# A change to a kernel

A Trainium2 kernel in raw Bass. Each change is traced through the code before it is run; then its result is given, and at the end why.

## The inputs

From the reference program:

~~~python
D_MODEL = 1024
BATCH = 1
SEQ = 512
DEPTH = 2
GRID_W = 64
ROPE_THETA = 500000.0
Q_BLOCK = 128
A_HEADS = 4
A_HEAD_DIM = 64
A_ROT = A_HEAD_DIM // 4
A_Q = A_HEADS * 2 * A_HEAD_DIM
A_K = A_HEADS * 2 * A_HEAD_DIM
A_V = A_HEADS * 2 * A_HEAD_DIM
B_HEADS = 8
B_NOPE = 64
B_ROPE = 32
B_V = 64
B_Q_RANK = 256
B_KV_RANK = 128
C_HEADS = 16
C_HEAD_DIM = 64
C_WIDTH = C_HEADS * C_HEAD_DIM
NA_ROWS = 8
NA_COLS = 16
N_GROUPS = 4
EXPERTS_PER_GROUP = 8
N_EXPERTS = N_GROUPS * EXPERTS_PER_GROUP
TOP_K = 2
D_EXPERT = 512
MOE_BLOCK = 128
DN_ALPHA = (2 * DEPTH) ** 0.25
DN_BETA = (8 * DEPTH) ** -0.25
LN_EPS = 1e-5
RMS_EPS = 1e-6
EVEN_IN = A_Q + A_K + A_V + B_Q_RANK + B_KV_RANK + B_ROPE
EVEN_SPLITS = (A_Q, A_Q + A_K, A_Q + A_K + A_V, A_Q + A_K + A_V + B_Q_RANK,
               A_Q + A_K + A_V + B_Q_RANK + B_KV_RANK)
EVEN_OUT = A_HEADS * 2 * A_HEAD_DIM + B_HEADS * B_V
N_EVEN = (DEPTH + 1) // 2
N_ODD = DEPTH // 2
RET_HEADS = 4
RET_DK = 128
RET_DV = 128
def setup_inputs(seed=0):
    out = dict(first_inputs(seed))
    for name, value in second_inputs(seed + 1).items():
        if name != "x":
            out[name + "_2"] = value
    return out
def setup_inputs(seed=0):
    import zlib
    import numpy as np
    out = dict(_drawn_inputs(seed))
    spreads = {}
    factors = {'even_lam_k2': 3.022,
     'even_subln_g': 4.19,
     'even_q_norm_g': 8.0,
     'even_kv_norm_g': 6.708,
     'odd_rel_bias': 8.0,
     'b_router_group': 7.7,
     'b_router_expert': 4.487,
     'norm_ffn_2': 3.04,
     'gdn_out_gain_2': 6.839,
     'lru_b_a_2': 200.0,
     'lru_b_x_2': 64.0,
     'ffn_conv_b_2': 5.498,
     'norm_final_2': 25.707,
     'lru_conv_b_2': 8.0,
     'lru_w_a_2': 3.055}
    for name, (base, spread) in spreads.items():
        noise = np.random.default_rng([zlib.crc32(name.encode()), seed]).standard_normal(out[name].shape)
        drawn = base * np.exp(spread * noise) if base else spread * noise
        out[name] = __import__('jax').numpy.asarray(drawn.astype(out[name].dtype))
    for name, factor in factors.items():
        out[name] = (out[name] * factor).astype(out[name].dtype)
    return out
~~~

## The kernel

This version passes the check below. Parts that the changes do not touch are left out, as marked.

~~~python
from contextlib import ExitStack
import math
import concourse.bass as bass
from concourse import mybir
ALU = mybir.AluOpType
ACT = mybir.ActivationFunctionType
F32 = mybir.dt.float32
F32R = mybir.dt.float32r
U32 = mybir.dt.uint32
I32 = mybir.dt.int32
AX_X = mybir.AxisListType.X
P = 128
D = 1024
S = 512
T = S // P
KD = D // P
# ... lines 17 to 27 left out
GROUPS, PER_GROUP, D_EXPERT = 4, 8, 512
EXPERTS = GROUPS * PER_GROUP
ROUTES = GROUPS + EXPERTS
TOP_K = 2
CAP = 96
KE = D_EXPERT // P
# ... lines 34 to 41 left out
LN_EPS, RMS_EPS = 1e-5, 1e-6
# ... lines 43 to 97 left out
        self.sem, self.seen = sem, {}
    def next(self, eng, k=1):
        self.seen[id(eng)] = self.seen.get(id(eng), 0) + k
        return self.seen[id(eng)]
# ... lines 102 to 119 left out
    def chunk(self, nk, width, cols, dmas=1, split=True):
# ... lines 121 to 128 left out
        self.nk, self.width, self.cols = nk, width, cols
        self.pair = slot // 2
def build(nc, a, out, stages=99):
    table, where = shape_constants()
    ctx = ExitStack()
    with ctx:
# ... lines 135 to 146 left out
        X = sb("X", [P, T, D])
        XH = sb_and_rounded("XH", [P, T, D])
        XT = sb_and_rounded("XT", [P, KD, S])
        const = sb_and_rounded("const", [P, table.shape[1]])
        lnp = sb("lnp", [P, 2, D])
# ... lines 152 to 155 left out
        st = sb("st", [P, 640])
# ... lines 157 to 171 left out
        dve_done = Signal(sem("dve_done"))
        act_done = Signal(sem("act_done"))
        pool_done = Signal(sem("pool_done"))
        sig = {}
        def signal(name):
            if name not in sig:
                sig[name] = Signal(sem(name))
            return sig[name]
# ... lines 180 to 188 left out
        U, W = {}, {}
        def plan_linear(name, n, nk=KD, width=BANK, per_chunk=T, dmas=1, split=True):
# ... lines 191 to 273 left out
        def plan_level(l):
            first = plan.take(2)
# ... lines 276 to 312 left out
        M = carve([("XE", (2, D)), ("XET", (2, KD, CAP)), ("hid", (2, D_EXPERT)), ("HT", (2, KE, CAP)), ("YE", (2, D))], 8192)
# ... lines 314 to 344 left out
        x_lo = big[:, 3 * T * D:4 * T * D].rearrange("p (t d) -> p t d", t=T)
# ... lines 346 to 365 left out
        def stat(*shape):
            n = math.prod(shape)
            v = st[:, n_stat[0]:n_stat[0] + n]
            n_stat[0] += n
            assert n_stat[0] <= 640
            if len(shape) == 2:
                v = v.rearrange("p (a b) -> p a b", a=shape[0])
            if len(shape) == 3:
                v = v.rearrange("p (a b c) -> p a b c", a=shape[0], b=shape[1])
            return v
# ... lines 376 to 379 left out
            return ap.broadcast_to(shape)
        sums, negmax, rcp = stat(64), stat(64), stat(64)
# ... lines 382 to 387 stand in the diff
        gb = stat(T, 2 * GDN_HEADS)
        beta, gg = stat(T, GDN_HEADS), stat(T, GDN_HEADS)
        sp1, sp2, sp3, sp4 = (stat(T, GDN_HEADS) for _ in range(4))
        gcol8, ge8 = stat(2, GDN_HEADS), stat(2, GDN_HEADS)
        cvec, sl1, sl2, sl3 = (stat(KD) for _ in range(4))
# ... lines 393 to 398 left out
        def slot_kn(s, nk=KD, n=BANK):
# ... lines 400 to 413 left out
        GATE, UP, DOWN = (0, 1), (2, 3), (4, 5)
        def nth_split(l, e, j, first=False, last=False):
# ... lines 416 to 447 left out
        def _(sp):
# ... lines 449 to 467 left out
            def load_experts(l):
# ... lines 469 to 498 left out
                with sp.If(overflow(sp) > 0):
                    for b in (2, 3, 6):
                        sp.wait_ge(full[b], base[b] + EXPERTS)
                    def weights(e):
                        for j, name in enumerate(("w_gate", "w_up", "w_down")):
                            nk, n = (KE, D) if j == 2 else (KD, D_EXPERT)
# ... lines 505 to 548 left out
        def _(pool):
            def power(dst, src, mul, add, ready, told):
                pool.wait_ge(signal(ready).sem, signal(ready).next(pool))
                pool.tensor_scalar(dst, src, mul, add, ALU.mult, ALU.add).then_inc(pool_done.sem, 1)
                pool.wait_ge(pool_done.sem, pool_done.next(pool))
                pool.tensor_tensor(dst, dst, k("minus_half").broadcast_to(list(dst.shape)), ALU.pow).then_inc(signal(told).sem, 1)
                pool.wait_ge(signal(told).sem, signal(told).next(pool))
# ... lines 556 to 566 stand in the diff
                    for j in range(TOP_K):
                        pool.indirect_dma_start(
# ... lines 569 to 574 stand in the diff
                    pool.indirect_dma_start(
                        M["XE"][0:CAP, e % 2, :], None, expert_rows, bass.IndirectOffsetOnAxis(ap=used[0:CAP, e:e + 1], axis=0),
                        bounds_check=EXPERTS * CAP - 1, oob_is_err=False,
                    ).then_inc(signal(f"rows_loaded{e % 2}").sem, 16)
                def scatter(e):
                    for b in (5, 6):
                        pool.wait_ge(drained[b], base[b] + e + 1)
                    pool.indirect_dma_start(
                        expert_rows, bass.IndirectOffsetOnAxis(ap=used[0:CAP, e:e + 1], axis=0), M["YE"][0:CAP, e % 2, :], None,
# ... lines 584 to 608 left out
            pool.memset(lnp[:, 0, :], 0.0).then_inc(pool_done.sem, 1)
            pool.wait_ge(pool_done.sem, pool_done.next(pool))
            pool.wait_ge(loaded[0], 16 * W["even_in"][2].loads)
            pool.dma_start(expert_rows.rearrange("(n p) d -> p n d", p=P), rep(lnp[:, 0, :], 1, EXPERTS * CAP // P)).then_inc(
# ... lines 613 to 615 left out
            pool.tensor_scalar(rstd[:, 0:T], ssq[:, 0:T], 1.0 / B_Q_RANK, RMS_EPS, ALU.mult, ALU.add).then_inc(pool_done.sem, 1)
            pool.wait_ge(pool_done.sem, pool_done.next(pool))
            pool.tensor_scalar(rstd[:, T:2 * T], ssq[:, T:2 * T], 1.0 / B_KV_RANK, RMS_EPS, ALU.mult, ALU.add).then_inc(
                pool_done.sem, 1)
            pool.wait_ge(pool_done.sem, pool_done.next(pool))
            pool.tensor_tensor(rstd[:, 0:2 * T], rstd[:, 0:2 * T], k("minus_half").broadcast_to([P, 2 * T]), ALU.pow).then_inc(
                signal("rstd_ready").sem, 1)
            pool.wait_ge(signal("rstd_ready").sem, signal("rstd_ready").next(pool))
            if on(2):
                power(rstd[:, 0:16], ssq[:, 0:16], 1.0 / 128, RMS_EPS, "a_ssq", "rstd_ready")
# ... lines 626 to 631 stand in the diff
                pool.wait_ge(signal("rows_zeroed").sem, signal("rows_zeroed").next(pool, 16))
                pool.wait_ge(signal("x_normed").sem, signal("x_normed").next(pool, T))
                norm_params(a["ln2_g"][0], a["ln2_b"][0])
                to_experts(0)
# ... lines 636 to 645 stand in the diff
                pool.wait_ge(signal("x_normed").sem, signal("x_normed").next(pool, 2 * T))
                norm_params(a["ln2_g"][1], a["ln2_b"][1])
                to_experts(1)
# ... lines 649 to 651 left out
                from_experts(1)
            def rms():
# ... lines 654 to 664 stand in the diff
                for t in range(T):
                    gd = N_["GD"][:, t, :].rearrange("p (h d) -> p h d", d=128)
# ... lines 667 to 670 left out
                    else:
                        ins.then_inc(pool_done.sem, 1)
                        pool.wait_ge(pool_done.sem, pool_done.next(pool))
                for t in range(T):
# ... lines 675 to 680 left out
                    if t < T - 1:
                        y = XH[:, t, :].rearrange("p (h d) -> p h d", d=128)
                        pool.tensor_tensor(y, y, rep(rstd[:, heads8], 2, 128), ALU.mult).then_inc(pool_done.sem, 1)
                        pool.wait_ge(pool_done.sem, pool_done.next(pool))
                        pool.tensor_tensor(XH[:, t, 0:512], XH[:, t, 0:512], N_["GR"][:, t, :], ALU.mult).then_inc(pool_done.sem, 1)
                        pool.wait_ge(pool_done.sem, pool_done.next(pool))
# ... lines 687 to 703 left out
        def _(act):
            def load(dst, src, name="small_loaded"):
                act.dma_start(dst, src).then_inc(signal(name).sem, 16)
            def transposed(name, dst=XT, gain=None, bias=None, gain_at=0):
                for i, u in enumerate(U[name]):
# ... lines 709 to 717 left out
                    else:
                        act.wait_ge(full[u.bank], u.n + 1)
                        act.activation(dst[:, i, :], ps(u)[:, :], ACT.Identity, scale=col(gain, gain_at + i), bias=col(bias, gain_at + i)).then_inc(
                            drained[u.bank], 1)
                        act.wait_ge(drained[u.bank], u.n + 1)
            def round_chunk(c):
                act.wait_ge(loaded[c.slot], 16 * c.loads)
                for ks in pieces(c):
                    act.activation(one_pass(hi(c)[:, ks, :]), raw(c)[:, ks, :], ACT.Copy).then_inc(rounded[c.pair], 1)
# ... lines 727 to 729 left out
            def rounded_T(name, gain=None, bias=None, gain_at=0):
                for i, u in enumerate(U[name]):
                    act.wait_ge(full[u.bank], u.n + 1)
                    dst = one_pass(XT[:, i, :])
                    if gain is None:
                        act.activation(dst, ps(u)[:, :], ACT.Copy).then_inc(signal("xt_rounded").sem, 1)
                    elif bias is None:
                        act.activation(dst, ps(u)[:, :], ACT.Copy, scale=col(gain, gain_at + i)).then_inc(signal("xt_rounded").sem, 1)
                    else:
                        act.activation(dst, ps(u)[:, :], ACT.Identity, scale=col(gain, gain_at + i), bias=col(bias, gain_at + i)).then_inc(signal("xt_rounded").sem, 1)
            def tiles_T(name):
                for i, u in enumerate(U[name]):
                    t, b = divmod(i, 2)
                    act.wait_ge(full[u.bank], u.n + 1)
# ... lines 744 to 749 stand in the diff
                    act.wait_ge(full[u.bank], u.n + 1)
                    act.activation(one_pass(XT[:, 4 * b:4 * b + 4, t * P:(t + 1) * P]), ps(u)[:, :].rearrange("p (k c) -> p k c", k=4), ACT.Copy).then_inc(
                        signal("xt_rounded").sem, 1)
            def linear(name, dst, n, width=BANK, ahead=1):
                for i, us in enumerate(U[name]):
# ... lines 755 to 757 left out
                    for t, u in enumerate(us):
                        act.wait_ge(full[u.bank], u.n + 1)
                        act.activation(dst[:, t, i * width:i * width + m], ps(u)[:, 0:m], ACT.Copy).then_inc(drained[u.bank], 1)
                        act.wait_ge(drained[u.bank], u.n + 1)
            def attention(name, then=None):
                c = att[name]
                u, buf, n = U[name], att[name]["buf"], att[name]["groups"] * T
                def group(g):
                    for j in range(2):
                        v = u["qk"][g][j]
                        act.wait_ge(full[v.bank], v.n + 1)
                        act.activation(buf["QKT"][0:c["width"], g % 2, j, :], ps(v)[0:c["width"], :], ACT.Copy).then_inc(
# ... lines 770 to 809 left out
            def experts(l):
# ... lines 811 to 817 left out
                def rows_T(e, half):
                    for b in range(2):
                        wait_use(full, b, e)
                        act.activation(one_pass(M["XET"][:, half, 4 * b:4 * b + 4, :].rearrange("p k c -> p (k c)")),
                                       psum[b][:, 0:4 * CAP], ACT.Copy).then_inc(signal("rows_rounded").sem, 1)
# ... lines 823 to 834 left out
                def stage(e, half, n, first=False, last=False, checked=True):
                    if not first:
                        round_half(e - 1, DOWN[0])
                    silu(e, half)
                    if not first:
                        round_half(e - 1, DOWN[1])
                    if not last:
                        round_half(e + 1, GATE[0])
                        rows_T(e + 1, 1 - half)
                        round_half(e + 1, GATE[1])
                    if not last:
                        round_half(e + 1, UP[0])
                    else:
                        for j in DOWN:
                            act.wait_ge(half_loaded[j - 4], 16 * (n0[j - 4] + EXPERTS + 1))
                            act.activation(one_pass(last_down(expert_hi, j)), last_down(expert_raw, j), ACT.Copy).then_inc(
                                signal("half_rounded").sem, 1)
                    if not first:
                        out_rows(e - 1, 1 - half, n - 1 + half, checked)
                    hidden_T(e, half)
                    if not last:
                        round_half(e + 1, UP[1])
# ... lines 857 to 885 left out
                    act.activation(unread, X[:, t, :], ACT.Square, accum_out=ssq[:, t:t + 1]).then_inc(signal("x_ssq").sem, 1)
                    act.wait_ge(signal("x_ssq").sem, signal("x_ssq").next(act))
# ... lines 888 to 940 left out
            for j, (o, w) in enumerate(((3 * A_QKV, B_Q_RANK), (3 * A_QKV + B_Q_RANK, B_KV_RANK))):
                for t in range(T):
                    ins = act.activation(E["tmp"][:, 0, 0:w], E["H"][:, t, o:o + w], ACT.Square,
                                         accum_out=ssq[:, j * T + t:j * T + t + 1])
# ... lines 945 to 955 left out
            for t in range(T):
                for j in range(2):
                    u = U["uq"][0][2 * t + j]
                    act.wait_ge(full[u.bank], u.n + 1)
                    act.activation(E["QB"][:, t, 4 * j:4 * j + 4, :], ps(u)[:, 0:4 * B_QK].rearrange("p (h d) -> p h d", h=4), ACT.Copy).then_inc(
                        drained[u.bank], 1)
                    act.wait_ge(drained[u.bank], u.n + 1)
            for t in range(T):
                for j in range(2):
# ... lines 965 to 967 left out
                    act.activation(E["KC"][:, t, 4 * j:4 * j + 4, 0:B_NOPE], kv[:, :, 0:B_NOPE], ACT.Copy).then_inc(act_done.sem, 1)
                    act.wait_ge(act_done.sem, act_done.next(act))
                    act.activation(E["VB"][:, t, 4 * j:4 * j + 4, :], kv[:, :, B_NOPE:], ACT.Copy).then_inc(drained[u.bank], 1)
# ... lines 971 to 977 left out
                tiles_T("ln10_T")
            if on(4):
# ... lines 980 to 987 stand in the diff
                attention("C", "odd_o")
                rounded_T("o1_T")
                round_chunk(W["odd_o"][1])
                tiles_T("ln11_T")
            if on(6):
                experts(1)
# ... lines 994 to 1005 stand in the diff
                    if i == 7:
                        act.wait_ge(signal("rotated").sem, signal("rotated").next(act))
                        load(N_["dret"], a["retention_decay"], "decay_loaded")
                    us = U["mix_in"][i]
# ... lines 1010 to 1017 left out
                    for t, u in enumerate(us):
                        act.wait_ge(full[u.bank], u.n + 1)
                        act.activation(dst[:, t, :], ps(u)[:, :], ACT.Silu if i in (3, 7) else ACT.Copy).then_inc(
# ... lines 1021 to 1023 left out
                act.activation(beta, gb[:, :, 0:GDN_HEADS], ACT.Tanh, scale=0.5).then_inc(act_done.sem, 1)
                act.wait_ge(act_done.sem, act_done.next(act))
                act.activation(sp1, sp1, ACT.Exp, scale=-1.0).then_inc(act_done.sem, 1)
                act.wait_ge(act_done.sem, act_done.next(act))
# ... lines 1028 to 1147 left out
        def _(pe):
# ... lines 1149 to 1160 left out
            def linear_raw(name, n, nk, width, src):
                for c, us in zip(W[name], U[name]):
                    pe.wait_ge(loaded[c.slot], 16 * c.loads)
                    w, m = raw(c), n // 2
                    for q, u in enumerate(us):
# ... lines 1166 to 1168 left out
                        for kk in range(nk):
                            ins = pe.matmul(ps(u)[:, 0:m], src[:, kk, t * P:(t + 1) * P], w[:, kk, h * m:h * m + m],
                                            start=(kk == 0), stop=(kk == nk - 1))
                        ins.then_inc(full[u.bank], 1)
            def product(dst, x_hi, x_lo, y_hi, y_lo, first, last):
                x_hi, x_lo, y_hi, y_lo = one_pass(x_hi), one_pass(x_lo), one_pass(y_hi), one_pass(y_lo)
                pe.matmul(dst, x_hi, y_hi, start=first, stop=False)
                pe.matmul(dst, x_hi, y_lo, start=False, stop=False)
                return pe.matmul(dst, x_lo, y_hi, start=False, stop=last)
# ... lines 1178 to 1189 stand in the diff
                            pe.wait_ge(split[c.pair], 2 * c.nth - 1)
                        if t == 0 and kk == c.nk // 2:
                            pe.wait_ge(split[c.pair], 2 * c.nth)
                        ins = product(ps(u)[:, 0:c.cols], XT[:, kk, t * P:(t + 1) * P], lo[:, t, kk * P:(kk + 1) * P], hi(c)[:, kk, :], raw(c)[:, kk, :],
                                      kk == 0, kk == c.nk - 1)
                    ins.then_inc(full[u.bank], 1)
            def linear_T(c, us, tiles, turned=None):
                for q, (u, m) in enumerate(zip(us, tiles)):
                    if u.n:
                        pe.wait_ge(drained[u.bank], u.n)
                    for kk in range(KD):
                        if q == 0 and turned:
                            pe.wait_ge(drained[U[turned][kk].bank], U[turned][kk].n + 1)
# ... lines 1203 to 1271 left out
            def turn_tile(name, src, t, told):
                pe.wait_ge(signal(told).sem, signal(told).next(pe))
                for b in range(2):
                    u = U[name][2 * t + b]
                    if u.n:
                        pe.wait_ge(drained[u.bank], u.n)
                    for j in range(4):
                        kk = 4 * b + j
                        ins = pe.transpose(ps(u)[:, j * P:(j + 1) * P], src[:, t, kk * P:(kk + 1) * P], ident)
                    ins.then_inc(full[u.bank], 1)
# ... lines 1282 to 1287 stand in the diff
                if t % 2 == 0 and u.n:
                    pe.wait_ge(drained[u.bank], u.n)
                for kk in range(KD):
                    ins = pe.matmul(ps(u)[:, o:o + ROUTES], XT[:, kk, t * P:(t + 1) * P], router[:, l, kk, :],
                                    start=(kk == 0), stop=(kk == KD - 1))
                if t % 2:
                    ins.then_inc(full[u.bank], 1)
# ... lines 1295 to 1301 left out
                ins = pe.matmul(ps(u)[:, 0:2 * EXPERTS], k("before"), R["M"][:, 2 * q:2 * q + 2, :].rearrange("p t e -> p (t e)"), start=False, stop=True)
                ins.then_inc(full[u.bank], 1)
            def mixer_out(name, turned, l):
                linear_chunk(W[name][0], U[name][0], turned=turned)
                c, us = W[name][1], U[name][1]
                normed = f"ln1{l}_T"
                linear_chunk(c, us, tiles=range(T - 1))
                turn_tile(normed, X, 0, "x_normed")
                linear_chunk(c, us, tiles=(T - 1,))
                turn_tile(normed, X, 1, "x_normed")
                logits(l, 0)
                turn_tile(normed, X, 2, "x_normed")
# ... lines 1314 to 1321 stand in the diff
                us = U[f"route{l}"]
                def wait_use(sems, b, e, more=0):
                    pe.wait_ge(sems[b], e + (base[b] + more))
                def rows_T(e, half, n):
                    pe.wait_ge(signal(f"rows_loaded{half}").sem, n * 16 + 16 * (1 + EXPERTS // 2 * l))
                    for b in range(2):
                        wait_use(drained, b, e)
                        for j in range(4):
                            ins = pe.transpose(psum[b][:, j * CAP:(j + 1) * CAP], M["XE"][0:CAP, half, :].rearrange("c (h p k) -> c h k p", h=2, k=4)[:, b, j, :], ident[0:CAP, 0:CAP])
                        ins.then_inc(full[b], 1)
                def up(e, half, first=False):
                    for b in range(2):
                        wait_use(drained, b, e, 1)
                    for js, b in ((GATE, 2), (UP, 3)):
                        wait_use(drained, b, e)
                        for kk in range(KD):
                            j = js[kk // 4]
                            if kk % 4 == 0:
                                pe.wait_ge(signal("half_split").sem, nth_split(l, e, j, first=first))
# ... lines 1341 to 1366 left out
                def stage(e, half, n, first=False, last=False):
                    up(e, half, first)
                    if not last:
                        rows_T(e + 1, 1 - half, n + half)
                    if not first:
                        down(e - 1, 1 - half)
                    hidden_T(e, half)
# ... lines 1374 to 1467 left out
                turn("o0_T", XH, None)
                mixer_out("even_o", "o0_T", 0)
# ... lines 1470 to 1479 stand in the diff
                    for v in us:
                        pe.wait_ge(drained[v.bank], v.n + 1)
# ... lines 1482 to 1487 left out
                turn("o1_T", XH, None)
                mixer_out("odd_o", "o1_T", 1)
# ... lines 1490 to 1499 stand in the diff
                    elif i:
                        linear_chunk(c, us)
# ... lines 1502 to 1653 left out
        def _(dve):
# ... lines 1655 to 1672 left out
            def rest_of_chunk(c):
                for i, ks in enumerate(pieces(c)):
                    w = raw(c)[:, ks, :]
                    dve.wait_ge(rounded[c.pair], 2 * c.nth - 1 + i)
                    dve.tensor_tensor(one_pass(w), w, parts(hi(c)[:, ks, :]), ALU.subtract).then_inc(split[c.pair], 1)
            def rest_of_T(name, gain=None, bias=None, gain_at=0, dst=XH):
                for i, u in enumerate(U[name]):
                    dve.wait_ge(signal("xt_rounded").sem, signal("xt_rounded").next(dve))
                    lo = dst[:, :, i * P:(i + 1) * P]
                    x = ps(u)[:, :].rearrange("p (t c) -> p t c", t=T)
                    h = parts(XT[:, i, :].rearrange("p (t c) -> p t c", t=T))
                    if gain is None:
                        dve.tensor_tensor(one_pass(lo), x, h, ALU.subtract).then_inc(drained[u.bank], 1)
                    elif bias is None:
                        dve.scalar_tensor_tensor(one_pass(lo), x, col(gain, gain_at + i), h, ALU.mult, ALU.subtract).then_inc(
                            drained[u.bank], 1)
                    else:
                        dve.tensor_scalar(lo, x, col(gain, gain_at + i), col(bias, gain_at + i), ALU.mult, ALU.add).then_inc(
                            dve_done.sem, 1)
                        dve.wait_ge(dve_done.sem, dve_done.next(dve))
                        dve.tensor_tensor(one_pass(lo), lo, h, ALU.subtract).then_inc(drained[u.bank], 1)
# ... lines 1694 to 1696 left out
            def half_stats(t, h):
                dve.bn_stats(bnst[:, t, h, :], X[:, t, h * BANK:(h + 1) * BANK]).then_inc(dve_done.sem, 1)
                dve.wait_ge(dve_done.sem, dve_done.next(dve))
# ... lines 1700 to 1711 stand in the diff
                dve.wait_ge(signal("x_normed").sem, signal("x_normed").next(dve))
            def rest_of_tile(name, t, dst):
                for b in range(2):
                    u = U[name][2 * t + b]
                    dve.wait_ge(signal("xt_rounded").sem, signal("xt_rounded").next(dve))
                    h = parts(XT[:, 4 * b:4 * b + 4, t * P:(t + 1) * P])
                    dve.tensor_tensor(one_pass(dst[:, t, b * BANK:(b + 1) * BANK].rearrange("p (k c) -> p k c", k=4)),
                                      ps(u)[:, :].rearrange("p (k c) -> p k c", k=4), h, ALU.subtract).then_inc(drained[u.bank], 1)
            def residual(name, scale, after=None, norm=False):
                for i, us in enumerate(U[name]):
                    if i == 1 and after:
                        rest_of_chunk(W[after][0])
                    for q, u in enumerate(us):
# ... lines 1725 to 1727 left out
                        dve.scalar_tensor_tensor(x, x, scale, ps(u)[:, :], ALU.mult, ALU.add).then_inc(drained[u.bank], 1)
# ... lines 1729 to 1734 left out
            def ffn_residual(l):
                for q, u in enumerate(U[f"ffn{l}_down"]):
                    t, c = divmod(q, 2)
                    dve.wait_ge(full[u.bank], u.n + 1)
                    x = X[:, t, c * BANK:(c + 1) * BANK]
                    dve.tensor_tensor(x, x, ps(u)[:, :], ALU.add).then_inc(drained[u.bank], 1)
                    dve.wait_ge(drained[u.bank], u.n + 1)
            def rms():
                for t in range(T):
                    dve.wait_ge(signal("rstd_ready").sem, signal("rstd_ready").next(dve))
                    dve.tensor_scalar(XH[:, t, :], X[:, t, :], rstd[:, t:t + 1], None, ALU.mult).then_inc(signal("xh_ready").sem, 1)
# ... lines 1746 to 1752 stand in the diff
                dve.wait_ge(signal("xh_ready").sem, signal("xh_ready").next(dve))
            def attention(name, then=None):
                c = att[name]
                u, buf, n = U[name], c["buf"], c["groups"] * T
                def bias(g):
                    for (half, b), v in u["bias"][g]:
                        dve.wait_ge(full[v.bank], v.n + 1)
                        dst = buf["bias"][half][:, :, :, :, 4 * b:4 * b + 4].rearrange("p b h s j -> p (b h s) j")
                        src = ps(v)[:, :].rearrange("p (j q) -> p q j", j=4)
                        dve.tensor_tensor(dst, src, rep(k("window")[:, 4 * b:4 * b + 4], 1, P), ALU.add).then_inc(
# ... lines 1763 to 1780 left out
                                dve.scalar_tensor_tensor(p, ps(v)[:, :], c["scale"], b, ALU.mult, ALU.add).then_inc(
                                    drained[v.bank], 1)
# ... lines 1783 to 1823 left out
            def choose(l, q):
# ... lines 1825 to 1827 left out
                logits = ps(u)[:, 0:2 * ROUTES].rearrange("p (t r) -> p t r", t=2)
# ... lines 1829 to 1861 left out
                dve.tensor_tensor(R["M"][:, ts, :], R["A"][:, ts, 0, :], R["A"][:, ts, 1, :], ALU.add).then_inc(dve_done.sem, 1)
# ... lines 1863 to 1912 left out
            def gate_weights(l):
                dve.wait_ge(signal("gexp").sem, signal("gexp").next(dve))
                dve.tensor_reduce(gsum, gdiff, AX_X, ALU.add).then_inc(dve_done.sem, 1)
                dve.wait_ge(dve_done.sem, dve_done.next(dve))
                dve.reciprocal(gw, gsum).then_inc(dve_done.sem, 1)
                dve.wait_ge(dve_done.sem, dve_done.next(dve))
                dve.wait_ge(signal("eexp").sem, signal("eexp").next(dve))
                dve.tensor_scalar(gsum, ediff, 1.0, None, ALU.add).then_inc(dve_done.sem, 1)
                dve.wait_ge(dve_done.sem, dve_done.next(dve))
                dve.reciprocal(gsum, gsum).then_inc(dve_done.sem, 1)
                dve.wait_ge(dve_done.sem, dve_done.next(dve))
                dve.tensor_tensor(wts[:, :, 0], gw, gsum, ALU.mult).then_inc(dve_done.sem, 1)
                dve.wait_ge(dve_done.sem, dve_done.next(dve))
                dve.tensor_tensor(wts[:, :, 1], wts[:, :, 0], ediff, ALU.mult).then_inc(dve_done.sem, 1)
                dve.wait_ge(dve_done.sem, dve_done.next(dve))
                dve.tensor_tensor(slotf, wts, over, ALU.mult).then_inc(dve_done.sem, 1)
                dve.wait_ge(dve_done.sem, dve_done.next(dve))
                dve.tensor_tensor(wts, wts, keep, ALU.mult).then_inc(dve_done.sem, 1)
                dve.wait_ge(dve_done.sem, dve_done.next(dve))
# ... lines 1932 to 1940 left out
            def experts(l):
# ... lines 1942 to 1949 left out
                def rest_of_half(e, j, first=False, last=False):
                    dve.wait_ge(signal("half_rounded").sem, nth_split(l, e, j, first, last))
                    dve.tensor_tensor(one_pass(expert_raw(j)), expert_raw(j), parts(expert_hi(j)), ALU.subtract).then_inc(signal("half_split").sem, 1)
                def rows_T(e, half):
                    for b in range(2):
                        dve.wait_ge(signal("rows_rounded").sem, e * 2 + (2 * EXPERTS * l + b + 1))
                        dve.tensor_tensor(one_pass(M["XET_lo"][:, half, 4 * b:4 * b + 4, :].rearrange("p k c -> p (k c)")), psum[b][:, 0:4 * CAP], parts(M["XET"][:, half, 4 * b:4 * b + 4, :].rearrange("p k c -> p (k c)")), ALU.subtract).then_inc(drained[b], 1)
                def hidden_T(e, half):
                    dve.wait_ge(signal("hidden_rounded").sem, e + (EXPERTS * l + 1))
                    dve.tensor_tensor(one_pass(M["HT_lo"][:, half, :, :].rearrange("p k c -> p (k c)")), psum[4][:, 0:KE * CAP], parts(M["HT"][:, half, :, :].rearrange("p k c -> p (k c)")), ALU.subtract).then_inc(drained[4], 1)
                def stage(e, half, first=False, last=False):
                    if not first:
                        for j in DOWN:
                            rest_of_half(e - 1, j)
                    if not last:
                        rest_of_half(e + 1, GATE[0])
                    hidden(e, half)
                    if not last:
                        rows_T(e + 1, 1 - half)
                        rest_of_half(e + 1, GATE[1])
                        rest_of_half(e + 1, UP[0])
                    else:
                        for j in DOWN:
                            dve.wait_ge(signal("half_rounded").sem, nth_split(l, e, j, last=True))
                            dve.tensor_tensor(one_pass(last_down(expert_raw, j)), last_down(expert_raw, j), parts(last_down(expert_hi, j)), ALU.subtract).then_inc(
                                signal("half_split").sem, 1)
# ... lines 1976 to 1990 stand in the diff
                stage(EXPERTS - 1, 1, last=True)
                with dve.If(overflow(dve, waits=False) > 0):
# ... lines 1993 to 1995 left out
                    dve.tensor_tensor(R["M"], R["tmp"][:, :, 0, :], R["tmp"][:, :, 1, :], ALU.add).then_inc(late_n.sem, 1)
                    dve.wait_ge(late_n.sem, late_n.next(dve))
                    with dve.Fori(0, EXPERTS) as e:
                        for t in range(T):
                            n = e * T + (t + 1)
                            dve.wait_ge(late(l, "silu"), n)
                            dve.tensor_tensor(M["lhid"], M["lhid"], psum[1][:, :], ALU.mult).then_inc(late(l, "hidden"), 1)
                            dve.wait_ge(late(l, "turned"), n)
                            dve.tensor_copy(M["lHT"].rearrange("p k c -> p (k c)"), psum[2][:, :]).then_inc(late(l, "hidden_T"), 1)
                            dve.wait_ge(late(l, "down"), n)
                            for j in range(2):
                                x = X[:, t, j * BANK:(j + 1) * BANK]
                                dve.scalar_tensor_tensor(x, psum[3 + j][:, :], R["M"][:, t, bass.ds(e, 1)], x, ALU.mult, ALU.add).then_inc(
                                    late(l, "added" if j else "half"), 1)
                    dve.wait_ge(late(l, "added"), EXPERTS * T)
# ... lines 2011 to 2023 stand in the diff
                if bias is None:
                    dve.tensor_scalar(dst, ps(u)[:, :], taps[-1], None, ALU.mult).then_inc(dve_done.sem, 1)
                    dve.wait_ge(dve_done.sem, dve_done.next(dve))
                else:
                    dve.tensor_scalar(dst, ps(u)[:, :], taps[-1], bias, ALU.mult, ALU.add).then_inc(dve_done.sem, 1)
# ... lines 2029 to 2039 left out
            def log1p(dst, e, w, ln, tmp):
                dve.tensor_scalar(tmp, w, 1.0, 1e-30, ALU.subtract, ALU.max).then_inc(dve_done.sem, 1)
# ... lines 2042 to 2059 left out
                dve.memset(G["S"], 0.0).then_inc(signal("state_ready").sem, 1)
# ... lines 2061 to 2141 left out
                    dve.tensor_tensor(G["S"], G["S"], rep(G["eg"][:, :, P - 1], 2, P), ALU.mult).then_inc(dve_done.sem, 1)
                    dve.wait_ge(dve_done.sem, dve_done.next(dve))
                    dve.tensor_tensor(G["S"], G["S"], heads(u), ALU.add).then_inc(drained[u.bank], 1)
# ... lines 2145 to 2212 left out
            dve.wait_ge(signal("rstd_ready").sem, signal("rstd_ready").next(dve))
# ... lines 2214 to 2236 left out
            if on(2):
# ... lines 2238 to 2243 left out
                dve.tensor_reduce(ssq[:, 0:16].rearrange("p (t h) -> p t h", t=T), sq.rearrange("p t (h d) -> p t h d", d=128), AX_X, ALU.add).then_inc(
                    signal("a_ssq").sem, 1)
                dve.wait_ge(signal("a_ssq").sem, signal("a_ssq").next(dve))
                dve.wait_ge(signal("rstd_ready").sem, signal("rstd_ready").next(dve))
                dve.tensor_scalar(rstd[:, 0:16], rstd[:, 0:16], 1.0 - LAMBDA_INIT, None, ALU.mult).then_inc(dve_done.sem, 1)
                dve.wait_ge(dve_done.sem, dve_done.next(dve))
                for t in range(T):
                    ov = XH[:, t, 0:512].rearrange("p (h d) -> p h d", d=128)
                    dve.tensor_tensor(ov, ov, rep(rstd[:, 4 * t:4 * t + 4], 2, 128), ALU.mult).then_inc(dve_done.sem, 1)
# ... lines 2253 to 2262 left out
                residual("even_o", ALPHA, norm=True)
            if on(4):
# ... lines 2265 to 2276 stand in the diff
                attention("C", "odd_o")
                rest_of_T("o1_T")
                rest_of_chunk(W["odd_o"][1])
                residual("odd_o", ALPHA, norm=True)
            if on(6):
# ... lines 2282 to 2297 stand in the diff
                    signal("ba_split").sem, 1)
                dve.wait_ge(signal("ba_split").sem, signal("ba_split").next(dve))
                for i in range(8):
                    if i < 7:
                        rest_of_chunk(W["mix_in"][i + 1])
                    if i == 3:
                        for us in U["mix_in"][0:2]:
# ... lines 2305 to 2374 left out
                dve.wait_ge(signal("rstd_ready").sem, signal("rstd_ready").next(dve, T))
# ... lines 2376 to 2459 left out
                    dve.wait_ge(signal("rstd_ready").sem, signal("rstd_ready").next(dve))
# ... lines 2461 to 2475 left out
~~~

## The check

Each version is built for the chip and then run in the instruction-level simulator with its race detector on. The run must end, and the outputs must be finite and agree with the reference within bounds. A version can fail by a data race, a semaphore race, a deadlock, NaN or inf, wrong values, a read of memory that it has not written, or a refusal by the build. The simulator fills memory that was never written with NaN and refuses most reads of bytes that still belong to an earlier tile.

## Change 1, to the kernel above

~~~diff
--- before.py
+++ after.py
@@ -382,6 +382,7 @@
         bnst, mv, rstd = stat(T, 2, 6), stat(T, 2), stat(32)
         ssq = stat(32)
         lam = stat(8)
+        neg_mean, scatter_mark = stat(T), stat(1)
         grp, gw, gsum, ediff = stat(T), stat(T), stat(T), stat(T)
         gdiff, ohg = stat(T, GROUPS), stat(T, GROUPS)
         ek, pos2, over, keep, slotf, wts, wtmp = (stat(T, TOP_K) for _ in range(7))
@@ -556,11 +557,11 @@
             def norm_params(g, b):
                 for i, v in enumerate((g, b)):
                     pool.dma_start(lnp[:, i, :], v.partition_broadcast(P)).then_inc(signal("ln_loaded").sem, 16)
+            def moments_rstd(t):
+                power(rstd[:, t:t + 1], ssq[:, 20 + t:21 + t], 1.0 / D, LN_EPS, "x_moments", "rstd_ready")
             def norm_rstd(t):
                 power(rstd[:, t:t + 1], mv[:, t, 1:2], 1.0, LN_EPS, "ln_stats", "rstd_ready")
             def to_experts(l):
-                pool.memset(M["XE"][0:CAP, :, :], 0.0).then_inc(pool_done.sem, 1)
-                pool.wait_ge(pool_done.sem, pool_done.next(pool))
                 for t in range(T):
                     if t % 2 == 0:
                         pool.wait_ge(signal("scatter_ready").sem, signal("scatter_ready").next(pool))
@@ -569,6 +570,10 @@
                             expert_rows, bass.IndirectOffsetOnAxis(ap=scat[:, TOP_K * t + j:TOP_K * t + j + 1], axis=0),
                             X[:, t, :], None, bounds_check=EXPERTS * CAP - 1, oob_is_err=False,
                         ).then_inc(signal("rows_sent").sem, 16)
+                pool.memset(scatter_mark, 0.0).then_inc(signal("scatter_issued").sem, 1)
+            def clear_rows():
+                pool.memset(M["XE"][0:CAP, :, :], 0.0).then_inc(pool_done.sem, 1)
+                pool.wait_ge(pool_done.sem, pool_done.next(pool))
             def rows_through(l):
                 base = U[f"moe{l}"]
                 def gather(e):
@@ -626,6 +631,7 @@
             if on(3):
                 pool.wait_ge(full[U["o0_T"][0].bank], U["o0_T"][0].n + 1)
                 norm_params(a["ln1_g"][0], a["ln1_b"][0])
+                clear_rows()
                 for t in range(T):
                     norm_rstd(t)
             if on(4):
@@ -636,10 +642,11 @@
                 rows_through(0)
                 from_experts(0)
                 for t in range(T):
-                    norm_rstd(t)
+                    moments_rstd(t)
             if on(5):
                 pool.wait_ge(full[U["o1_T"][0].bank], U["o1_T"][0].n + 1)
                 norm_params(a["ln1_g"][1], a["ln1_b"][1])
+                clear_rows()
                 for t in range(T):
                     norm_rstd(t)
             if on(6):
@@ -654,11 +661,11 @@
                 for t in range(T):
                     power(rstd[:, t:t + 1], ssq[:, t:t + 1], 1.0 / D, RMS_EPS, "x_ssq", "rstd_ready")
             if on(7):
+                moments_rstd(0)
                 for t in range(T):
-                    norm_rstd(t)
-                    if t:
-                        power(rstd[:, T + t - 1:T + t], ssq[:, t - 1:t], 1.0 / D, RMS_EPS, "x_ssq", "rstd_ready")
-                power(rstd[:, 2 * T - 1:2 * T], ssq[:, T - 1:T], 1.0 / D, RMS_EPS, "x_ssq", "rstd_ready")
+                    if t + 1 < T:
+                        moments_rstd(t + 1)
+                    power(rstd[:, T + t:T + t + 1], ssq[:, t:t + 1], 1.0 / D, RMS_EPS, "x_ssq", "rms_ready")
                 for us in [r["o"] for r in U["ret"]] + [U["mix_in"][7]]:
                     for u in us:
                         pool.wait_ge(drained[u.bank], u.n + 1)
@@ -744,6 +751,15 @@
                     act.activation(XT[:, 4 * b:4 * b + 4, t * P:(t + 1) * P], ps(u)[:, :].rearrange("p (k c) -> p k c", k=4), ACT.Copy).then_inc(
                         drained[u.bank], 1)
                     act.wait_ge(drained[u.bank], u.n + 1)
+            def moments(t):
+                act.wait_ge(signal("x_combined").sem, signal("x_combined").next(act))
+                act.activation(XH[:, t, :], X[:, t, :], ACT.Copy, accum_out=ssq[:, 16 + t:17 + t]).then_inc(act_done.sem, 1)
+                act.wait_ge(act_done.sem, act_done.next(act))
+                act.activation(neg_mean[:, t:t + 1], ssq[:, 16 + t:17 + t], ACT.Copy, scale=-1.0 / D).then_inc(act_done.sem, 1)
+                act.wait_ge(act_done.sem, act_done.next(act))
+                act.activation(XH[:, t, :], X[:, t, :], ACT.Square, bias=neg_mean[:, t:t + 1], accum_out=ssq[:, 20 + t:21 + t]).then_inc(
+                    signal("x_moments").sem, 1)
+                act.wait_ge(signal("x_moments").sem, signal("x_moments").next(act))
             def rounded_tile(name, t):
                 for b in range(2):
                     u = U[name][2 * t + b]
@@ -980,8 +996,12 @@
                 experts(0)
                 for c in W["qkv"][0:1]:
                     round_chunk(c)
+                moments(0)
+                moments(1)
                 for t in range(T):
                     rounded_tile("ln20_T", t)
+                    if t + 2 < T:
+                        moments(t + 2)
             if on(5):
                 linear("qkv", C["H"], 3 * D)
                 act.wait_ge(signal("x_normed").sem, signal("x_normed").next(act, 2 * T))
@@ -994,12 +1014,16 @@
             if on(7):
                 round_chunk(W["mix_in"][0])
                 act.wait_ge(signal("x_normed").sem, signal("x_normed").next(act, T))
+                moments(0)
+                moments(1)
                 for t in range(T):
                     act.wait_ge(signal("x_normed").sem, signal("x_normed").next(act))
                     act.activation(XH[:, t, :], X[:, t, :], ACT.Square, accum_out=ssq[:, t:t + 1]).then_inc(signal("x_ssq").sem, 1)
                     act.wait_ge(signal("x_ssq").sem, signal("x_ssq").next(act))
                     if t:
                         rounded_tile("rms0_T", t - 1)
+                    if t + 2 < T:
+                        moments(t + 2)
                 rounded_tile("rms0_T", T - 1)
                 for i in range(8):
                     round_next("mix_in", i)
@@ -1178,12 +1202,14 @@
             def linear(name, lo=XH, turned=None):
                 for i, (c, us) in enumerate(zip(W[name], U[name])):
                     linear_chunk(c, us, lo, turned if i == 0 else None)
-            def linear_chunk(c, us, lo=XH, turned=None, tiles=range(T)):
+            def linear_chunk(c, us, lo=XH, turned=None, tiles=range(T), between=None):
                 for t in tiles:
                     u = us[t]
                     if u.n:
                         pe.wait_ge(drained[u.bank], u.n)
                     for kk in range(c.nk):
+                        if between and kk == c.nk // 2:
+                            between()
                         if t == 0 and turned:
                             pe.wait_ge(drained[U[turned][kk].bank], U[turned][kk].n + 1)
                         if t == 0 and kk == 0:
@@ -1282,6 +1308,12 @@
             def turned_tile(name, t):
                 for u in U[name][2 * t:2 * t + 2]:
                     pe.wait_ge(drained[u.bank], u.n + 1)
+            def first_chunk_by_tile(name, turned, src, told, lo):
+                turn_tile(turned, src, 0, told)
+                for t in range(T):
+                    turned_tile(turned, t)
+                    linear_chunk(W[name][0], U[name][0], lo, tiles=(t,),
+                                 between=(lambda: turn_tile(turned, src, t + 1, told)) if t + 1 < T else None)
             def logits(l, t):
                 turned_tile(f"ln1{l}_T", t)
                 u, o = U[f"route{l}"][t // 2], t % 2 * ROUTES
@@ -1314,8 +1346,8 @@
                 logits(l, 1)
                 turn_tile(normed, X, 3, "x_normed")
                 logits(l, 2)
+                logits(l, 3)
                 positions(l, 0)
-                logits(l, 3)
                 positions(l, 1)
             def experts(l):
                 base = U[f"moe{l}"]
@@ -1470,10 +1502,7 @@
             if on(4):
                 experts(0)
             if on(5):
-                for t in range(T):
-                    turn_tile("ln20_T", X, t, "x_normed")
-                    turned_tile("ln20_T", t)
-                    linear_chunk(W["qkv"][0], U["qkv"][0], x_lo, tiles=(t,))
+                first_chunk_by_tile("qkv", "ln20_T", X, "x_normed", x_lo)
                 for c, us in zip(W["qkv"][1:], U["qkv"][1:]):
                     linear_chunk(c, us, x_lo)
                 for us in U["qkv"]:
@@ -1490,10 +1519,7 @@
             if on(6):
                 experts(1)
             if on(7):
-                for t in range(T):
-                    turn_tile("rms0_T", XH, t, "xh_ready")
-                    turned_tile("rms0_T", t)
-                    linear_chunk(W["mix_in"][0], U["mix_in"][0], tiles=(t,))
+                first_chunk_by_tile("mix_in", "rms0_T", XH, "xh_ready", XH)
                 for i, (c, us) in enumerate(zip(W["mix_in"], U["mix_in"])):
                     if i in (4, 5, 6):
                         linear_T(c, us, range(4))
@@ -1700,12 +1726,13 @@
             def mean_var(t):
                 dve.bn_aggr(mv[:, t, :], bnst[:, t, :, :].rearrange("p a b -> p (a b)")).then_inc(signal("ln_stats").sem, 1)
                 dve.wait_ge(signal("ln_stats").sem, signal("ln_stats").next(dve))
-            def norm_tile(t):
+            def norm_tile(t, shift=None):
                 x = X[:, t, :]
+                shift, sub = (mv[:, t, 0:1], ALU.subtract) if shift is None else (shift, ALU.add)
                 dve.wait_ge(signal("rstd_ready").sem, signal("rstd_ready").next(dve))
                 if t == 0:
                     dve.wait_ge(signal("ln_loaded").sem, signal("ln_loaded").next(dve, 32))
-                dve.scalar_tensor_tensor(x, x, mv[:, t, 0:1], lnp[:, 0, :], ALU.subtract, ALU.mult).then_inc(dve_done.sem, 1)
+                dve.scalar_tensor_tensor(x, x, shift, lnp[:, 0, :], sub, ALU.mult).then_inc(dve_done.sem, 1)
                 dve.wait_ge(dve_done.sem, dve_done.next(dve))
                 dve.scalar_tensor_tensor(x, x, rstd[:, t:t + 1], lnp[:, 1, :], ALU.mult, ALU.add).then_inc(
                     signal("x_normed").sem, 1)
@@ -1746,7 +1773,7 @@
                     dve.wait_ge(signal("xh_ready").sem, signal("xh_ready").next(dve))
             def scaled_tile(t):
                 x = XH[:, t, :]
-                dve.wait_ge(signal("rstd_ready").sem, signal("rstd_ready").next(dve))
+                dve.wait_ge(signal("rms_ready").sem, signal("rms_ready").next(dve))
                 if t == 0:
                     dve.wait_ge(signal("gain_loaded").sem, signal("gain_loaded").next(dve, 16))
                 dve.scalar_tensor_tensor(x, X[:, t, :], rstd[:, T + t:T + t + 1], gain_row, ALU.mult, ALU.mult).then_inc(signal("xh_ready").sem, 1)
@@ -1976,15 +2003,17 @@
                     hidden_T(e, half)
                     if not last:
                         rest_of_half(e + 1, UP[1])
-                for j in GATE + UP:
+                dve.wait_ge(signal("scatter_issued").sem, signal("scatter_issued").next(dve))
+                for j in GATE + UP[0:1]:
                     rest_of_half(0, j, first=True)
-                gate_weights(l)
+                rows_T(0, 0)
+                rest_of_half(0, UP[1], first=True)
+                stage(0, 0, first=True)
                 dve.wait_ge(signal("rows_sent").sem, signal("rows_sent").next(dve, 16 * T * TOP_K))
                 for t in range(T):
                     dve.tensor_scalar(X[:, t, :], X[:, t, :], ALPHA, None, ALU.mult).then_inc(dve_done.sem, 1)
                     dve.wait_ge(dve_done.sem, dve_done.next(dve))
-                rows_T(0, 0)
-                stage(0, 0, first=True)
+                gate_weights(l)
                 with dve.Fori(0, EXPERTS // 2 - 1) as i:
                     stage(i * 2 + 1, 1)
                     stage(i * 2 + 2, 0)
@@ -2011,13 +2040,11 @@
                     dve.wait_ge(late(l, "half"), EXPERTS * T)
             def combine(t):
                 dve.wait_ge(signal(f"rows_back{t}").sem, signal(f"rows_back{t}").next(dve, 16 * TOP_K))
-                for j, y in enumerate((XH[:, t, :], M["YG"][:, t, :])):
-                    dve.scalar_tensor_tensor(X[:, t, :], y, wts[:, t, j:j + 1], X[:, t, :], ALU.mult, ALU.add).then_inc(
-                        dve_done.sem, 1)
-                    dve.wait_ge(dve_done.sem, dve_done.next(dve))
-                for h in range(2):
-                    half_stats(t, h)
-                mean_var(t)
+                x = X[:, t, :]
+                dve.scalar_tensor_tensor(x, XH[:, t, :], wts[:, t, 0:1], x, ALU.mult, ALU.add).then_inc(dve_done.sem, 1)
+                dve.wait_ge(dve_done.sem, dve_done.next(dve))
+                dve.scalar_tensor_tensor(x, M["YG"][:, t, :], wts[:, t, 1:2], x, ALU.mult, ALU.add).then_inc(signal("x_combined").sem, 1)
+                dve.wait_ge(signal("x_combined").sem, signal("x_combined").next(dve))
             def conv(dst, u, taps, bias=None, told=None):
                 dve.wait_ge(full[u.bank], u.n + 1)
                 n = len(taps)
@@ -2265,12 +2292,15 @@
                 route(0)
                 experts(0)
                 rest_of_chunk(W["qkv"][0])
+                combine(0)
+                combine(1)
+                norm_tile(0, neg_mean[:, 0:1])
                 for t in range(T):
-                    combine(t)
-                    if t:
-                        rest_of_tile("ln20_T", t - 1, x_lo)
-                    norm_tile(t)
-                rest_of_tile("ln20_T", T - 1, x_lo)
+                    if t + 2 < T:
+                        combine(t + 2)
+                    rest_of_tile("ln20_T", t, x_lo)
+                    if t + 1 < T:
+                        norm_tile(t + 1, neg_mean[:, t + 1:t + 2])
             if on(5):
                 for c in W["qkv"][1:]:
                     rest_of_chunk(c)
@@ -2282,16 +2312,19 @@
                 route(1)
                 experts(1)
                 rest_of_chunk(W["mix_in"][0])
+                combine(0)
+                combine(1)
+                norm_tile(0, neg_mean[:, 0:1])
+                combine(2)
+                scaled_tile(0)
                 for t in range(T):
-                    combine(t)
-                    norm_tile(t)
-                    if t:
-                        scaled_tile(t - 1)
-                    if t > 1:
-                        rest_of_tile("rms0_T", t - 2, XH)
-                scaled_tile(T - 1)
-                for t in (T - 2, T - 1):
+                    if t + 1 < T:
+                        norm_tile(t + 1, neg_mean[:, t + 1:t + 2])
                     rest_of_tile("rms0_T", t, XH)
+                    if t + 3 < T:
+                        combine(t + 3)
+                    if t + 1 < T:
+                        scaled_tile(t + 1)
             if on(7):
                 cut(ba_hi, ba_w[:, :, :])
                 dve.tensor_tensor(one_pass(ba_w[:, :, :]), ba_w[:, :, :], parts(ba_hi), ALU.subtract).then_inc(
~~~

### Trace

1. Hunks in order.
- `stat`: adds `neg_mean` (4 columns) and `scatter_mark` (1).
- Pool: adds `moments_rstd`; the `M["XE"]` memset becomes `clear_rows`, called in on(3) and on(5); a memset now increments `scatter_issued`.
- Pool on(4) and on(7): wait on `x_moments`; the RMS power now tells `rms_ready`.
- Act: `moments` writes `XH[:, t]`, `ssq` 16..23 and `neg_mean`.
- PE: `between` and `first_chunk_by_tile`; `logits(l, 3)` goes ahead of `positions(l, 0)`.
- DVE: `norm_tile` shift, `scaled_tile` wait, start of `experts`, `combine`, and the tile loops of on(4) and on(7).

2. Does `st` hold 5 more columns? Printed: 192 + 48 + 8 + 32 + 32 + 8 = 320; new 5; 16 + 32 + 56 = 104, giving 429. With 4 GDN heads, 32 + 32 + 64 + 16 + 32 = 176 more, giving 605 of 640. Lines 393 to 398 are left out and may add some. The columns up to `cvec` leave 35.

3. Arithmetic and operands. `moments(t)` sums X into `ssq[16+t]`, scales by -1/D into `neg_mean`, then takes Square with that bias, accumulating into `ssq[20+t]`. Power with 1/D and LN_EPS gives (var + eps)^-0.5. `norm_tile` with ALU.add computes (x - mean)·gain, then ·rstd + bias. Bias is a [P,1] SBUF operand and scale an immediate, the forms the Trainium skill gives for ACTIVATE in "ScalarE: Activation LUTs". Every same-engine read-after-write there has a wait: `act_done` after the sum and after the scale. The values match LayerNorm.

4. Who may touch `XH[:, t]` when `moments(t)` dumps into it? `combine(t)` waits `rows_back{t}`, reads XH, waits, and only its second op increments `x_combined`. Act waits for count t+1 in layer 0 and T+t+1 in layer 1. So gather, DVE read and Act write are chained. In on(7), `moments(t)` precedes the x_ssq Square on Act with its own waits; `scaled_tile(t)` waits `rms_ready`, which follows `x_ssq`. The order holds.

5. X and the statistics. DVE overwrites X[t] in `norm_tile(t)` after `rstd_ready`, which Pool gives after `x_moments`, which Act gives after the Square. The same chain covers `neg_mean`. Reuse in layer 1: Act writes after a new `x_combined`, from DVE, which had consumed layer 0's values and Pool's results. Ordered.

6. Counts. `x_combined`: 4 per layer from DVE, 4 per layer awaited by Act. `x_moments`: 4 from Act; Pool takes 4 in on(4), and 1 + 3 in on(7). `ln_stats` loses 4 increments and 4 Pool waits in each of on(4) and on(7). `rstd_ready` for the tile norms of on(7): 4 given by `moments_rstd`, 4 taken by `norm_tile`; `rms_ready`: 4 and 4. Each new semaphore has one incrementing engine, so no wait can be met by different increments.

7. Can on(4) deadlock? DVE: combine 0, 1; norm 0; combine 2; rest 0; norm 1; combine 3; rest 1; norm 2; rest 2; norm 3; rest 3. Act: moments 0, 1; rounded 0; moments 2; rounded 1; moments 3; rounded 2, 3. Rest 0 needs rounded 0, which needs turn 0, which needs norm 0: available. Rounded 1 stands behind moments 2, and combine 2 is before rest 0. Rest 1 needs rounded 1 and hence turn 1, from norm 1. Norm 3 needs moments 3, after rounded 1, with combine 3 issued before rest 1. No cycle.

8. on(7). DVE: combine 0, 1; norm 0; combine 2; scaled 0; norm 1; rest 0; combine 3; scaled 1; norm 2; rest 1; scaled 2; norm 3; rest 2; scaled 3; rest 3. Pool: moments 0, moments 1, rms 0, moments 2, rms 1, moments 3, rms 2, rms 3. Scaled 0 needs `x_ssq` 0, which Act issues after moments 0 and 1 and x_normed 0. Rest 0 needs rounded 0, behind moments 2 (combine 2 done) and x_ssq 1 (norm 1 done). Scaled 2 needs moments 3, behind rounded 0, and combine 3 is done. The last trip needs only x_ssq 3 and turn 3. It drains.

9. Transposes inside an open accumulation. `turn_tile(t + 1)` runs at kk = 4 of tile t. Could it hit the accumulating bank and clear its bits? Say qkv[0][t] shared a bank with tile t+1's turn. Planned turn first, the old linear tile t would wait for a turn not yet issued; planned linear first, the old turn would wait for a drain that Act gives in `linear("qkv", ...)`, after the rounding of that very turn. Either would have hung the passing version, so the banks differ. The same reasoning serves `mix_in[0]`. The zero region stays in its own bank. The lambda is called inside its own iteration, so t is correct; `tiles=(t,)` calls it once. DVE's norm for t+1 does not depend on that linear.

10. `logits(l, 3)` before `positions(l, 0)`. Full of route unit 1 now arrives before positions 0. Positions 0 reads `R["M"][:, 0:2]`; choose(1) writes `R["M"][:, ts]`, tiles 2 and 3 by the printed slice pattern. A shared bank of unit 1 and positions 0 would have hung before, since unit 1 was half-filled. Lines 1295 to 1301 are left out; a further operand cannot be seen there. Logits 3 needs only turned tile 3, which is upstream of routing.

11. Early `clear_rows`. It follows full of `o0_T[0]` (or `o1_T[0]`), a transpose that needs the finished XH tiles. Do attention buffers under `M["XE"]` still have readers? Anything feeding XH is done by then; what follows uses XH, XT, X and weights. Routing's R buffers cannot overlap XE, because the old memset ran unordered against DVE's `choose`. The carve offsets and line 1468's neighbourhood are partly left out, so some exposure remains. Nothing printed writes XE between the clear and the first gather.

12. DVE `experts` start. `scatter_issued` is incremented after Pool has issued all scatters; Pool there waits only `scatter_ready`, from the route that DVE has finished. No cycle. The half splits keep the order GATE0, GATE1, UP0, UP1, so `nth_split` counts hold. `rows_T(0, 0)` before UP1: its chain is gather, PE transpose, Act rounding; PE's `rows_T` has no wait on `half_split`. The X scaling still follows `rows_sent` at 128. `gate_weights` still precedes `combine` and the late block; its Act inputs are awaited by name. Lines 1932 to 1940 are left out.

13. `scatter_mark` is written twice by Pool with no own wait, but DVE awaits the first and Pool later awaits DVE, so the writes are ordered. `x_lo` writes now follow combines at least as late as before: combine 2 precedes rest 0.

14. Weighing: no printed line gives a fault. The riskiest new access is the early memset of `M["XE"]`, held by `pool.wait_ge(full[U["o0_T"][0].bank], U["o0_T"][0].n + 1)`, with the overlay unseen. The forecast is a pass, with residual risk of a race.

Verdict before the run: it passes the check (chance of passing: 80 in 100).

### Result

The version passed the check. It also gave the right result on a Trainium2 chip.

## Why change 1 passed

A near version failed with a data race:

~~~text
RaceCondition: Single-core race (core 0)
READ(st) without proper synchronization with prior op WRITE(st) which is Pool instruction #216, but this READ is only synchronized with Pool instructions through #214.
Prior Instruction I-1217 :  PL TensorTensor wait:S[pool_done]>=21 out=[dt.float32@st_set+252:[[640, 128], [1, 1]]] in=[dt.float32@st_set+252:[[640, 128], [1, 1]], dt.float32@const_set+384:[[2306, 128], [1, 1]]] op=AluOpType.pow  update:S[rstd_ready]++1
[cut]
~~~

From that version to this one:

~~~diff
--- before.py
+++ after.py
@@ -666,5 +666,5 @@
                     if t + 1 < T:
                         moments_rstd(t + 1)
-                    power(rstd[:, T + t:T + t + 1], ssq[:, t:t + 1], 1.0 / D, RMS_EPS, "x_ssq", "rstd_ready")
+                    power(rstd[:, T + t:T + t + 1], ssq[:, t:t + 1], 1.0 / D, RMS_EPS, "x_ssq", "rms_ready")
                 for us in [r["o"] for r in U["ret"]] + [U["mix_in"][7]]:
                     for u in us:
@@ -1021,8 +1021,8 @@
                     act.activation(XH[:, t, :], X[:, t, :], ACT.Square, accum_out=ssq[:, t:t + 1]).then_inc(signal("x_ssq").sem, 1)
                     act.wait_ge(signal("x_ssq").sem, signal("x_ssq").next(act))
+                    if t:
+                        rounded_tile("rms0_T", t - 1)
                     if t + 2 < T:
                         moments(t + 2)
-                    if t:
-                        rounded_tile("rms0_T", t - 1)
                 rounded_tile("rms0_T", T - 1)
                 for i in range(8):
@@ -1774,5 +1774,5 @@
             def scaled_tile(t):
                 x = XH[:, t, :]
-                dve.wait_ge(signal("rstd_ready").sem, signal("rstd_ready").next(dve))
+                dve.wait_ge(signal("rms_ready").sem, signal("rms_ready").next(dve))
                 if t == 0:
                     dve.wait_ge(signal("gain_loaded").sem, signal("gain_loaded").next(dve, 16))
~~~

The easiest place to break is on(7). Pool emits moments 0, moments 1, RMS 0, moments 2, RMS 1, moments 3, RMS 2, RMS 3. DVE consumes norm 0, scaled 0, norm 1, scaled 1 and so on, so the two orders differ.

The near version told both kinds through `rstd_ready`. There `scaled_tile(0)` made the second wait of the stage, and the second increment came from moments 1. It could therefore read `rstd[:, T:T + 1]` before RMS 0 had written it. The message fits: by the `stat` calls `rstd` begins at column 192 + 48 + 8 = 248, so `st_set+252` is `rstd[:, 4:5]`, written by the `pow` of RMS 0 (Pool #216). The read was ordered only through #214, which is likely the `pow` of moments 1, two instructions earlier. The reading instruction is not named; `scaled_tile(0)` is likely.

Here the RMS power tells `"rms_ready"` and `scaled_tile` waits on `signal("rms_ready")`. For the moments and RMS powers of these tiles each semaphore then has four increments and four DVE waits, both in tile order. The Act lines in the diff mend a separate fault: with `moments(3)` ahead of `rounded_tile("rms0_T", 0)`, Act would wait for combine 3, which DVE issues only after rest 0, and rest 0 needs rounded 0. By the printed code that is a deadlock, but the message reports only the race. The rule comes from the code: a counted wait names a position in the producer's order, not a value. The moments chain itself is closed by `x_combined`, `act_done` and `x_moments`.

The trace in hindsight. The forecast was right. Steps 6 and 8 decided it: separate counts of 4 and 4, and both engines' orders written out; setting them side by side gives the near version's fault, though the trace never says that one shared semaphore would mispair them. The last inference of step 6 is false: one incrementing engine does not keep a wait from being met by a different increment. In the near version Pool alone incremented `rstd_ready`, and the wait of `scaled_tile(0)` was still met by moments 1. What makes the new waits safe is that each semaphore's increments and waits come in the same tile order. Steps 1, 6 and 8 also place the second DVE tile loop in on(7), while the printed code has it under `if on(6):`; this does not change the orders. Step 2 rested on left-out lines 393 to 398 and an assumed head count of 4; step 10 on 1295 to 1301; step 11 on unseen carve offsets; step 12 on 1932 to 1940. The pass settles the space doubt for the build, and the check found no race from the early clear or the reordered logits.

To carry over. When a change reorders producer work that shares one counted semaphore, write the increments and the waits side by side by value; if a wait's number falls on another value's increment, equal totals do not make it safe.
